# A change to a kernel

A Trainium2 kernel in Tile. Each change is traced through the code before it is run; then its result is given, and at the end why.

## The inputs

From the reference program:

~~~python
D_MODEL = 1024
BATCH = 1
SEQ = 512
DEPTH = 2
GRID_W = 64
CTX_LEN = 256
HEAD_DIM = 64
BRANCH_WIDTH = D_MODEL // 2
FOURIER_GROUP_DIM = 64
FOURIER_GROUPS = BRANCH_WIDTH // FOURIER_GROUP_DIM
CONV_WIDTH = BRANCH_WIDTH
CONV_KERNEL = 31
GQA_Q_HEADS = BRANCH_WIDTH // HEAD_DIM
GQA_GROUP = 4
GQA_KV_HEADS = GQA_Q_HEADS // GQA_GROUP
DIFF_QK_DIM = HEAD_DIM
DIFF_V_DIM = 2 * HEAD_DIM
DIFF_HEADS = BRANCH_WIDTH // DIFF_V_DIM
N_BRANCH = 4
FFN_HIDDEN = -(-8 * D_MODEL // (3 * 256)) * 256
ROPE_BASE = 10000.0
AXIS_ROT_DIM = HEAD_DIM // 2
Q_BLOCK = 128
EPS = 1e-6
LN_EPS = 1e-5
_IN_SIZES = (BRANCH_WIDTH,
             2 * CONV_WIDTH,
             GQA_Q_HEADS * HEAD_DIM,
             GQA_KV_HEADS * HEAD_DIM,
             GQA_KV_HEADS * HEAD_DIM,
             DIFF_HEADS * 2 * DIFF_QK_DIM,
             DIFF_HEADS * 2 * DIFF_QK_DIM,
             DIFF_HEADS * DIFF_V_DIM,
             N_BRANCH * D_MODEL)
IN_COLS = sum(_IN_SIZES)
~~~

The reference program's inputs, by name, type and shape:

~~~text
x: float32 [1, 512, 1024]
c: float32 [1, 1024]
ctx: float32 [1, 256, 1024]
c_ctx: float32 [1024]
w_ada: float32 [2, 1024, 6144]
b_ada: float32 [2, 6144]
norm_mix: float32 [2, 1024]
w_in: float32 [2, 1024, 7936]
w_four: float32 [2, 512, 1024]
conv_w: float32 [2, 31, 512]
conv_b: float32 [2, 512]
conv_ln_g: float32 [2, 512]
conv_ln_b: float32 [2, 512]
w_conv: float32 [2, 512, 1024]
q_norm: float32 [2, 64]
k_norm: float32 [2, 64]
w_gqa: float32 [2, 512, 1024]
lam_q1: float32 [2, 64]
lam_k1: float32 [2, 64]
lam_q2: float32 [2, 64]
lam_k2: float32 [2, 64]
diff_norm: float32 [2, 128]
w_diff: float32 [2, 512, 1024]
w_out: float32 [2, 1024, 1024]
norm_ffn: float32 [2, 1024]
w_ffn1: float32 [2, 1024, 2816]
w_ffn3: float32 [2, 1024, 2816]
w_ffn2: float32 [2, 2816, 1024]
final_norm: float32 [1024]
~~~

## The kernel

This version passes the check below. Parts that the changes do not touch are left out, as marked.

~~~python
import math
from contextlib import ExitStack
import numpy as np
import concourse.bass as bass
import concourse.tile as tile
from concourse import mybir
from concourse.masks import make_identity
from concourse._compat import with_exitstack
F32 = mybir.dt.float32
F32R = mybir.dt.float32r
AF = mybir.ActivationFunctionType
ALU = mybir.AluOpType
AX = mybir.AxisListType
PSUM = bass.MemoryType.PSUM
DRAM = bass.MemoryType.DRAM
P = 128
D = 1024
NC_ = D // P
X = 512
CT = 256
NTOK = X + CT
DEPTH = 2
FF = 2816
NF = FF // P
KT = 31
# ... lines 26 to 29 left out
CO = X + KT - 1
OFF_F, OFF_C, OFF_GQ, OFF_GK, OFF_GV, OFF_DQ, OFF_DK, OFF_DV, OFF_G = (
    0, 512, 1536, 2048, 2176, 2304, 2816, 3328, 3840)
def segs(lo, hi):
    out = []
    if lo < X:
        out.append((lo, min(hi, X), 0))
    if hi > X:
        out.append((max(lo, X), hi, 1))
    return out
@with_exitstack
def block_kernel(ctx: ExitStack, tc: tile.TileContext, x, c, ctx_in, c_ctx, w_ada, b_ada, norm_mix, w_in,
# ... lines 42 to 45 left out
    cp = ctx.enter_context(tc.tile_pool(name="cp", bufs=1))
    hp = ctx.enter_context(tc.tile_pool(name="hp", bufs=1))
    accp = ctx.enter_context(tc.tile_pool(name="accp", bufs=8))
    wp = ctx.enter_context(tc.tile_pool(name="wp", bufs=4))
    tp = ctx.enter_context(tc.tile_pool(name="tp", bufs=3))
    smp = ctx.enter_context(tc.tile_pool(name="smp", bufs=6))
    dp = ctx.enter_context(tc.tile_pool(name="dp", bufs=1, space=DRAM))
    def ttile(n=512, name="t"):
        t = tp.tile([P, 512], F32, tag="t", name=name)
        return t[:, :n]
# ... lines 56 to 67 left out
    cosT = cp.tile([P, X], F32, name="cosT")
    sinT = cp.tile([P, X], F32, name="sinT")
    cols = cp.tile([P, 4, P], F32, name="cols")
    sil = cp.tile([P, NC_, 32], F32, name="sil")
    neglam = cp.tile([P, DEPTH], F32, name="neglam")
    xd = dp.tile([NC_, P, NTOK], F32, name="xd")
    C_BADA, C_NM, C_NF = 0, 96, 112
    mods = {}
# ... lines 76 to 83 stand in the diff
                c0 = b * 2048 + j * 512
                nc.sync.dma_start(w, w_ada[l, k * P:(k + 1) * P, c0:c0 + 512])
                nc.tensor.matmul(pa[32 * j:32 * j + 32, :512], lhsT=sil[:, k, :], rhs=w,
                                 start=(k == 0), stop=(k == NC_ - 1), tile_position=(0, 32 * j))
# ... lines 88 to 94 stand in the diff
            mods[l] = cp.tile([P, 48, 2], F32, tag=f"mod{l}", name=f"mod{l}")
        m = mods[l]
        src = pt[:, :512].rearrange("p (q j r) -> p j q r", q=4, j=4, r=32)[:, :, :, 0:2]
        nc.vector.tensor_copy(m[:, b * 16:(b + 1) * 16, :].rearrange("p (j q) r -> p j q r", j=4), src)
        for r in range(2):
            nc.vector.tensor_add(m[:, b * 16:(b + 1) * 16, r], m[:, b * 16:(b + 1) * 16, r],
                                 cols[:, 0, C_BADA + 48 * l + 16 * b:C_BADA + 48 * l + 16 * (b + 1)])
        def fold(o, cn):
            for r in range(2):
                nc.vector.tensor_scalar(m[:, o:o + 8, r], m[:, o:o + 8, r], 1.0, None, op0=ALU.add)
                nc.vector.tensor_mul(m[:, o:o + 8, r], m[:, o:o + 8, r], cols[:, 0, cn + 8 * l:cn + 8 * l + 8])
        if b == 0:
            fold(8, C_NM)
        if b == 1:
            nc.vector.tensor_scalar(m[:, 16:24, :], m[:, 16:24, :], 0.5, None, op0=ALU.mult)
        if b == 2:
            fold(32, C_NF)
        yield
    xT = []
    with ExitStack() as st:
        ip = st.enter_context(tc.tile_pool(name="ip", bufs=1, reuse_waits="tile"))
        ps = st.enter_context(tc.tile_pool(name="ips", bufs=8, space=PSUM, reuse_waits="tile"))
        rows = [ip.tile([P, P], F32, name=f"rows{g}") for g in range(4)]
# ... lines 118 to 134 left out
        xrow = ip.tile([P, 6, D], F32, name="xrow")
        nc.scalar.dma_start(xrow[:, 0:4], x.rearrange("o (t p) d -> p (o t) d", p=P))
        nc.scalar.dma_start(xrow[:, 4:6], ctx_in.rearrange("o (t p) d -> p (o t) d", p=P))
        for g in (3, 0, 1, 2):
            pc = ps.tile([P, 512], F32, tag="T", name="pc")
# ... lines 140 to 142 left out
        th = smp.tile([P, 16], F32, tag="sil", name="th")
        nc.scalar.activation(th, cols[:, 3, 24:40], AF.Tanh, scale=0.5)
        nc.vector.tensor_scalar(th, th, 0.5, 0.5, op0=ALU.mult, op1=ALU.add)
        for r in range(2):
            nc.vector.tensor_mul(sil[:, :, r], th[:, 8 * r:8 * r + 8], cols[:, 3, 24 + 8 * r:32 + 8 * r])
        nc.vector.tensor_scalar(cols[:, 1:3, 0:4 * KT], cols[:, 1:3, 0:4 * KT], 0.5, None, op0=ALU.mult)
        nc.vector.tensor_scalar(cols[:, 3, 8:24], cols[:, 3, 8:24], 0.5, None, op0=ALU.mult)
        for l in range(DEPTH):
            li = 0.8 - 0.6 * math.exp(-0.3 * l)
            nc.vector.tensor_scalar(col(3, 40 + l), col(3, 40 + l), 1.0 - li, None, op0=ALU.mult)
        for cch in range(NC_):
            xc = accp.tile([P, NTOK], F32, tag="acc", name="xT")
            for lo, hi in ((0, 384), (384, 768)):
                pt = ps.tile([P, 512], F32, tag="T", name="ptx")
                for t in range(lo // P, hi // P):
# ... lines 158 to 164 stand in the diff
        lamv = ip.tile([P, 4, DEPTH, 64], F32, name="lamv")
        for i, v in enumerate((lam_q1, lam_k1, lam_q2, lam_k2)):
            nc.scalar.dma_start(lamv[:, i], v.unsqueeze(0).to_broadcast([P, DEPTH, 64]))
        lq = ip.tile([P, 2, DEPTH, 64], F32, name="lq")
        ls = ip.tile([P, 2, DEPTH], F32, name="ls")
        for i in range(2):
            nc.vector.tensor_mul(lq[:, i], lamv[:, 2 * i], lamv[:, 2 * i + 1])
        nc.vector.reduce_sum(ls, lq, axis=AX.X)
        nc.scalar.activation(ls, ls, AF.Exp)
        nc.vector.tensor_sub(neglam, ls[:, 1], ls[:, 0])
        for l in range(DEPTH):
            li = 0.8 - 0.6 * math.exp(-0.3 * l)
            nc.vector.tensor_scalar(neglam[:, l:l + 1], neglam[:, l:l + 1], -li, None, op0=ALU.add)
    def rstd(stat, n, scale, eps, name="r"):
        v = smp.tile([P, 16], F32, tag="var", name="var")
        nc.vector.tensor_scalar(v[:, :n], stat, scale, eps, op0=ALU.mult, op1=ALU.add)
# ... lines 181 to 187 stand in the diff
            if k == 0:
                nc.scalar.activation(acc, xs[k][:, lo:hi], AF.Square)
            else:
# ... lines 191 to 201 stand in the diff
            hn = ttile(hi - lo, "hn")
            nc.vector.tensor_mul(hn, xs[k][:, lo:hi], pb[:, :hi - lo])
            for a, b, rr in segs(lo, hi):
                nc.vector.tensor_scalar(hn[:, a - lo:b - lo], hn[:, a - lo:b - lo], mod[:, oA + k, rr:rr + 1],
                                        mod[:, oB + k, rr:rr + 1], op0=ALU.mult, op1=ALU.add)
            nc.scalar.copy(h[:, 0, k, lo:hi], hn)
            nc.vector.tensor_sub(h[:, 1, k, lo:hi], hn, h[:, 0, k, lo:hi])
    def wsplit(st, n):
        wh = wp.tile([P, 4, P], F32R, tag="wh", name="wh")
        nc.scalar.copy(wh[:, :n], st[:, :n])
        wl = wp.tile([P, 4, P], F32R, tag="wl", name="wl")
        nc.vector.tensor_sub(wl[:, :n], st[:, :n], wh[:, :n])
        return [(wh[:, i], wl[:, i]) for i in range(n)]
    def wload(W, r0, c0, nk):
        res = []
        for kb in range(0, nk, 4):
            n = min(4, nk - kb)
            s = wp.tile([P, 4, P], F32, tag="ws", name="ws", bufs=3)
            nc.sync.dma_start(s[:, :n], W[r0 + kb * P:r0 + (kb + n) * P, c0:c0 + P].rearrange("(c p) n -> p c n", p=P))
            res += wsplit(s, n)
        return res
    def wload_pair(W, j):
        res = []
        for kb in range(0, NC_, 4):
            s = wp.tile([P, 4, P], F32, tag="ws", name="ws", bufs=3)
            for a in range(2):
                c0 = OFF_GQ + 64 * (j + 4 * a)
                nc.sync.dma_start(s[:, :, 64 * a:64 * a + 64],
                                  W[kb * P:(kb + 4) * P, c0:c0 + 64].rearrange("(c p) n -> p c n", p=P))
            res += wsplit(s, 4)
        return res
    def wload_gqa(W, c0):
        s = wp.tile([P, 4, P], F32, tag="ws", name="ws", bufs=3)
        for a in range(2):
            nc.sync.dma_start(s[64 * a:64 * a + 64],
                              W[256 * a:256 * a + 256, c0:c0 + P].rearrange("(c p) n -> p c n", p=64))
# ... lines 238 to 245 left out
    for l in range(DEPTH):
        last = l == DEPTH - 1
        NT = X if last else NTOK
        nqt = NT // P
        halves = [(0, X)] if last else [(0, 384), (384, 768)]
        kvh = [(0, 384), (384, 768)]
# ... lines 252 to 258 stand in the diff
                for d in shape:
                    n *= d
                t = sp.tile([P, 2 * NTOK], dt, tag="s", name=name)
                v = t[:, :n]
                if len(shape) == 2:
                    v = v.rearrange("p (a b) -> p a b", a=shape[0])
                if len(shape) == 3:
                    v = v.rearrange("p (a b c) -> p a b c", a=shape[0], b=shape[1])
                return v
            def etile(n=NTOK, name="e"):
                t = sp.tile([P, NTOK], F32, tag="e", name=name, bufs=3)
                return t[:, :n]
# ... lines 271 to 282 stand in the diff
                return (lambda k: h[:, 0, k, lo:hi]), (lambda k: h[:, 1, k, lo:hi])
            def gt_tile(n):
                t = sp.tile([P, halves[0][1]], F32, tag="g", name="tg", bufs=2)
                return t[:, :n]
            def unit(ws, lo, hi):
# ... lines 288 to 290 left out
            r52 = [(0, X)] if last else [(0, X), (X, NTOK)]
            NU = X + KT - 1 if last else UB
            NA = X if last else AB
            def utile(n, name):
                return sp.tile([P, NU], F32, tag="u", name=name, bufs=5)[:, :n]
            ubw = [(0, 15), (15 + X, 15 + X + 15)]
            if not last:
                ubw = [(0, 15), (15 + X, CO + 15), (CO + 15 + CT, UB)]
            ub, ca = [], []
            for cch in range(4):
# ... lines 301 to 305 left out
                for lo, hi in r52:
                    pg = unit(wg, lo, hi)
                    tg = ttile(hi - lo, "tg")
                    nc.scalar.activation(tg, pg, AF.Tanh, scale=0.5)
                    pa = unit(wa, lo, hi)
                    uo = 15 + lo if lo < X else CO + 15 + lo - X
                    nc.vector.scalar_tensor_tensor(u[:, uo:uo + hi - lo], tg, 1.0, pa, op0=ALU.add, op1=ALU.mult)
                ub.append(u)
            def conv_taps():
                for cch in range(4):
                    a = utile(NA, "ca")
                    for t in range(KT):
                        u = ub[cch][:, t:t + NA]
                        w = cols[:, cw, 4 * t + cch:4 * t + cch + 1]
                        if t == 0:
                            nc.vector.tensor_scalar(a, u, w, col(3, 4 * l + cch), op0=ALU.mult, op1=ALU.add)
                        else:
                            nc.vector.scalar_tensor_tensor(a, u, w, a, op0=ALU.mult, op1=ALU.add)
                    ca.append(a)
            NR = 384 if not last else 256
            zs = stile([4, NR], name="zs")
            zd = stile([4, NR], name="zd")
            zm = smp.tile([P, 4, 2], F32, tag="zm", name="zm", bufs=1)
            dft = [stile([2, X], name="dft") for _ in range(2)]
# ... lines 330 to 373 left out
            for cch in range(4):
# ... lines 375 to 381 left out
                if not last:
                    po = bank()
                    for kt in range(4, 6):
                        nc.tensor.matmul(po[:, :CT], lhsT=us[kt // 3][:, kt % 3, cch * P:(cch + 1) * P],
                                         rhs=dftb[:, 1 + kt - 4], start=(kt == 4), stop=(kt == 5))
                    nc.scalar.copy(y[:, 0, X:], po[:, :CT])
                    nc.vector.tensor_sub(y[:, 1, X:], po[:, :CT], y[:, 0, X:])
                yhl.append(y)
            macc = []
            def gate_units(b, yh):
                res = []
                for n in range(NC_):
                    box = {}
                    for hi_, (lo, hi) in enumerate(halves):
                        def f(n=n, lo=lo, hi=hi, hi_=hi_, box=box):
                            if hi_ == 0:
# ... lines 398 to 402 left out
                                if b == 0:
                                    macc.append(accp.tile([P, NTOK], F32, tag="acc", name="macc"))
                            pg = unit(box["g"], lo, hi)
                            tg = gt_tile(hi - lo)
                            nc.scalar.activation(tg, pg, AF.Tanh, scale=0.5)
# ... lines 408 to 410 left out
                            if b == 0:
                                nc.vector.scalar_tensor_tensor(m, tg, 1.0, py, op0=ALU.add, op1=ALU.mult)
                            else:
                                nc.vector.scalar_tensor_tensor(tg, tg, 1.0, py, op0=ALU.add, op1=ALU.mult)
                                nc.vector.tensor_add(m, m, tg)
                        res.append(f)
                return res
            four_units = gate_units(0, yhl)
            def rot_rope(src, o):
                rot = ttile(X, "rot")
                for bl in range(4):
                    nc.gpsimd.dma_start(rot[bl * 32:bl * 32 + 32], src[(bl ^ 1) * 32:(bl ^ 1) * 32 + 32, :X])
                nc.vector.tensor_mul(rot, rot, sinT)
                nc.vector.tensor_mul(src[:, :X], src[:, :X], cosT)
                nc.vector.tensor_add(o[:, :X], src[:, :X], rot)
            def split(src, n, name):
                y = stile([2, NTOK], F32R, name)
# ... lines 428 to 433 stand in the diff
                pst = bank()
                for lo, hi in hs:
                    pu = unit(ws, lo, hi)
                    sq = ttile(hi - lo, "sq")
                    nc.scalar.activation(sq, pu, AF.Square)
                    nc.scalar.activation(e[:, lo:hi], pu, AF.Copy, scale=gcol)
                    for t in range(lo // P, hi // P):
                        nc.tensor.matmul(pst[:, 2 * t:2 * t + 2], lhsT=sq[:, t * P - lo:(t + 1) * P - lo], rhs=half2,
# ... lines 442 to 444 left out
                r = rstd(pst[:, :2 * nt], 2 * nt, 1.0 / 64, EPS)
                if isq:
                    rq = smp.tile([P, 12], F32, tag="rq", name="rq", bufs=2)
                    nc.vector.tensor_scalar(rq[:, :2 * nt], r[:, :2 * nt], 0.125, None, op0=ALU.mult)
                    return e, rq
                for lo, hi in hs:
                    pr = bank()
                    for t in range(lo // P, hi // P):
                        for a in range(2):
                            nc.tensor.matmul(pr[64 * a:64 * a + 64, t * P - lo:(t + 1) * P - lo],
# ... lines 455 to 461 stand in the diff
                    nc.scalar.copy(e[:, lo:hi], unit(ws, lo, hi))
                for a, b in ((0, 4), (4, 6)):
                    pv = bank()
# ... lines 465 to 485 stand in the diff
                    b = min(nkt, a + 4)
                    pb = bank()
                    for t in range(a, b):
                        nc.tensor.transpose(pb[:, (t - a) * P:(t - a + 1) * P], e[:, t * P:(t + 1) * P], ident)
                    src = pb[:, :(b - a) * P].rearrange("p (t q) -> p t q", q=P)
                    nc.scalar.copy(pt[:, 0, a:b], src)
                    nc.vector.tensor_sub(pt[:, 1, a:b], src, pt[:, 0, a:b])
                return pt
            def krange(t):
                return (0, NTOK) if t < 4 else (X, CT)
            yc = []
            def conv_ln():
                chs = ca
                accs = [etile(name="cs")]
                rr = [(0, X, 0)] if last else [(0, X, 0), (X, NTOK, CO)]
                s = accs[0]
                for a, b, o in rr:
                    nc.vector.tensor_add(s[:, a:b], chs[0][:, o:o + b - a], chs[1][:, o:o + b - a])
                    for i in (2, 3):
                        nc.vector.tensor_add(s[:, a:b], s[:, a:b], chs[i][:, o:o + b - a])
                vs = etile(name="vs")
                for a, b, o in rr:
                    pm = bank()
                    nc.tensor.matmul(pm[:, :b - a], lhsT=mean1.to_broadcast([P, P]), rhs=s[:, a:b], start=True, stop=True)
                    for i in range(4):
                        nc.vector.tensor_sub(chs[i][:, o:o + b - a], chs[i][:, o:o + b - a], pm[:, :b - a])
                        if i == 0:
                            nc.scalar.activation(vs[:, a:b], chs[i][:, o:o + b - a], AF.Square)
                        else:
                            q = ttile(b - a, "csq")
                            nc.scalar.activation(q, chs[i][:, o:o + b - a], AF.Square)
                            nc.vector.tensor_add(vs[:, a:b], vs[:, a:b], q)
                    pst = bank()
                    nt = (b - a) // P
                    for t in range(nt):
                        nc.tensor.matmul(pst[:, t:t + 1], lhsT=vs[:, a + t * P:a + (t + 1) * P], rhs=ones2[:, 0:1],
                                         start=True, stop=True)
                    r = rstd(pst[:, :nt], nt, 1.0 / 512, LN_EPS)
                    pr = bank()
                    for t in range(nt):
                        nc.tensor.transpose(pr[:, t * P:(t + 1) * P], r[:, t:t + 1].to_broadcast([P, P]), ident)
                    for i in range(4):
# ... lines 528 to 540 stand in the diff
            kg = qk_gqa(wload(w_in[l], 0, OFF_GK, NC_), kvh, col(3, 44 + l), False)
            vg = stile([6, 2, P], F32R, "vg")
            def store_vg(pv, a, b):
                src = pv.rearrange("p (t g d) -> p t g d", g=2, d=64)
                nc.scalar.copy(vg[:, a:b, :, 0:64], src)
# ... lines 546 to 552 stand in the diff
                def __init__(self, units, steps):
                    self.u, self.n, self.steps, self.i, self.d = units, len(units), steps, 0, 0
                def step(self):
                    self.i += 1
                    want = self.n * self.i // self.steps
                    while self.d < want:
                        self.u[self.d]()
# ... lines 560 to 602 stand in the diff
                n = hs[-1][1]
                ws = wload(w_in[l], 0, c0, NC_)
                e = etile(name="qkd")
# ... lines 606 to 612 stand in the diff
                v = stile([2, 6, P], F32R, "vd")
                def store_vd(pv, a, b, v=v):
                    src = pv.rearrange("p (t d) -> p t d", d=P)
                    nc.scalar.copy(v[:, 0, a:b], src)
                    nc.vector.tensor_sub(v[:, 1, a:b], src, v[:, 0, a:b])
                v_tok(wload(w_in[l], 0, OFF_DV + hd * P, NC_), store_vd)
                o = ytile("yd")
# ... lines 620 to 634 stand in the diff
                    pt = transp(es[0], nk // P)
                    if t % 4 == 0:
# ... lines 637 to 644 stand in the diff
                    if t % 4 == 3 or t == nqt - 1:
                        lo = (t // 4) * 512
                        n = (t + 1) * P - lo
                        nc.scalar.copy(o[:, lo:lo + n], pvs[:, :n])
                    fill.step()
                for lo, hi in halves:
                    sq = ttile(hi - lo, "osq")
                    nc.scalar.activation(sq, o[:, lo:hi], AF.Square)
                    nt = (hi - lo) // P
                    pst = bank()
                    for t in range(nt):
                        nc.tensor.matmul(pst[:, t:t + 1], lhsT=sq[:, t * P:(t + 1) * P], rhs=ones2[:, 0:1],
                                         start=True, stop=True)
                    r = rstd(pst[:, :nt], nt, 1.0 / P, EPS)
                    pr = bank()
                    for t in range(nt):
# ... lines 661 to 671 stand in the diff
                    for _ in range(2):
                        if ada:
                            try:
# ... lines 675 to 681 stand in the diff
            gp = st.enter_context(tc.tile_pool(name="gp", bufs=14, reuse_waits="tile"))
# ... lines 683 to 688 stand in the diff
            for n in range(NC_):
                mg.append(gp.tile([P, 2, NTOK], F32R, tag="g", name="mg"))
            for lo, hi in oh:
                for n in range(NC_):
                    nc.scalar.copy(mg[n][:, 0, lo:hi], macc[n][:, lo:hi])
                    nc.vector.tensor_sub(mg[n][:, 1, lo:hi], macc[n][:, lo:hi], mg[n][:, 0, lo:hi])
            for n in range(NC_):
                xc = accp.tile([P, NTOK], F32, tag="acc", name="xT")
                nc.gpsimd.dma_start(xc[:, :NT], xd[n, :, :NT])
                xT.append(xc)
            def resid(pu, n, lo, hi, og):
                for a, b, rr in segs(lo, hi):
                    nc.vector.scalar_tensor_tensor(xT[n][:, a:b], pu[:, a - lo:b - lo], mod[:, og + n, rr:rr + 1],
                                                   xT[n][:, a:b], op0=ALU.mult, op1=ALU.add)
            h = hp.tile([P, 2, NC_, NTOK], F32R, tag="h", name="h")
            for lo, hi in oh:
                for n in range(NC_):
                    ws = wload(w_out[l], 0, n * P, NC_)
# ... lines 707 to 717 stand in the diff
                for lo, hi in rngs:
                    p1 = fbank()[:, :hi - lo]
                    mm3(p1, w1, lambda k: h[:, 0, k, lo:hi], lambda k: h[:, 1, k, lo:hi])
                    t = gp.tile([P, 512], F32, tag="tf", name="tf", bufs=2)[:, :hi - lo]
                    nc.scalar.activation(t, p1, AF.Silu)
# ... lines 723 to 725 left out
                    nc.scalar.copy(g[:, 0, lo:hi], t)
                    nc.vector.tensor_sub(g[:, 1, lo:hi], t, g[:, 0, lo:hi])
            groups = [list(range(0, 8)), list(range(8, 15)), list(range(15, 22))]
            for gi, grp_ in enumerate(groups):
                gt = []
                for f in grp_:
                    gt.append(gp.tile([P, 2, NTOK], F32R, tag="g", name="g"))
                todo = [([f], halves) for f in grp_]
                if gi == 0 and last:
# ... lines 735 to 737 left out
                for fs, rngs in todo:
                    for f in fs:
                        ffn_up(f, gt[f - grp_[0]], rngs)
                    for _ in range(2):
                        if ada:
                            try:
                                next(ada[0])
                            except StopIteration:
                                ada.pop(0)
# ... lines 747 to 754 left out
            if last:
                gb = gp.tile([P, 2 * NTOK], F32, tag="g", name="gb")[:, :D]
                nc.gpsimd.dma_start(gb, final_norm.unsqueeze(0).to_broadcast([P, D]))
                for lo, hi in oh:
                    nt = (hi - lo) // P
                    acc = ttile(hi - lo, "nacc")
                    for k in range(NC_):
                        if k == 0:
                            nc.scalar.activation(acc, xT[k][:, lo:hi], AF.Square)
# ... lines 764 to 767 left out
                    pst = fbank()
# ... lines 769 to 772 left out
                    for t in range(nt):
                        ot = gp.tile([P, 2 * NTOK], F32, tag="g", name="ot")
                        for q in range(2):
                            pt = fbank()
# ... lines 777 to 785 left out
    row = (tok // 64).astype(np.float32)
# ... lines 787 to 798 left out
        lo = -np.sin(a)
        lo[0] = 1.0 - 2.0 * (np.arange(L) % 2)
# ... lines 801 to 811 left out
def kernel(**inputs):
# ... lines 813 to 817 left out
    for name in _INS + _CONSTS:
        a = np.ascontiguousarray(consts[name] if name in consts else inputs[name])
        arrays[f"in_{name}_dram"] = a
        args.append(nc.dram_tensor(f"in_{name}_dram", a.shape, mybir.dt.from_np(a.dtype), kind="ExternalInput").ap())
    for i, (shape, dtype) in enumerate(_OUTS):
        args.append(nc.dram_tensor(f"out_{i}_dram", shape, mybir.dt.from_np(np.dtype(dtype)), kind="ExternalOutput").ap())
# ... lines 824 to 827 left out
~~~

## The check

Each version is built for the chip and then run in the instruction-level simulator with its race detector on. The run must end, and the outputs must be finite and agree with the reference within bounds. A version can fail by a data race, a semaphore race, a deadlock, NaN or inf, wrong values, a read of memory that it has not written, or a refusal by the build. The simulator fills memory that was never written with NaN and refuses most reads of bytes that still belong to an earlier tile. Tile gives a tile its slot at its first write; tiles of one tag take their slots in the order in which the code first writes them, while other ready work may be reordered; a deadlock over slots is found when the kernel is built. The race detector takes semaphore waits and drains, with what follows from them, as order. Queue order serves between TensorE's matmuls and transposes, except in the row-tile case below; on another engine it does not order a compute instruction's write after an earlier compute instruction's read, whatever the distance. It also counts as data races, when nothing orders them, two engines on one PSUM bank and 32-partition quadrant, reads included; two matmuls from different row tiles of one tiling mode into one bank and quadrant; and two Pool instructions in which different Q7 cores both read or both write the same 16 partitions, the cores being counted from each operand's start partition. A wait on an engine's compute instruction covers its earlier compute instructions. Most reads of SBUF or PSUM bytes last written under another tensor's name are refused, padding included.

## Change 1, to the kernel above

~~~diff
--- before.py
+++ after.py
@@ -76,8 +76,8 @@
     def col(g, i):
         return cols[:, g, i:i + 1]
     psx = ctx.enter_context(ExitStack())
-    def ada_steps(l, b, pool, tag, shape, wtile, pkw={}):
-        pa = pool.tile(shape, F32, tag=tag, name="pa", **pkw)
+    def ada_steps(l, b, ptile, wtile):
+        pa = ptile()
         for k in range(NC_):
             for j in range(4):
                 w = wtile()
@@ -88,7 +88,7 @@
             yield
         row = ttile(name="adarow")
         nc.vector.tensor_copy(row, pa[:, :512])
-        pt = pool.tile(shape, F32, tag=tag, name="pat", **pkw)
+        pt = ptile()
         for q in range(4):
             nc.tensor.transpose(pt[:, q * P:(q + 1) * P], row[:, q * P:(q + 1) * P], ident)
         if b == 0:
@@ -158,7 +158,7 @@
                     nc.tensor.transpose(pt[:, t * P - lo:(t + 1) * P - lo], xrow[:, t, cch * P:(cch + 1) * P], ident)
                 nc.scalar.copy(xc[:, lo:hi], pt[:, :384])
             xT.append(xc)
-        for _ in ada_steps(0, 0, ps, "T", [P, 512], lambda: ip.tile([P, 512], F32, tag="wada", name="wada", bufs=16)):
+        for _ in ada_steps(0, 0, lambda: ps.tile([P, 512], F32, tag="T", name="pa"), lambda: ip.tile([P, 512], F32, tag="wada", name="wada", bufs=16)):
             pass
         nc.scalar.dma_start(cosT, t_cos)
         nc.scalar.dma_start(sinT, t_sin)
@@ -181,7 +181,7 @@
         r = smp.tile([P, 16], F32, tag="rst", name=name)
         nc.gpsimd.tensor_tensor(r[:, :n], v[:, :n], mhalf[:, :n], op=ALU.pow)
         return r
-    def norm_range(pool, xs, h, mod, oA, oB, lo, hi):
+    def norm_range(bank, xs, h, mod, oA, oB, lo, hi):
         nt = (hi - lo) // P
         acc = ttile(hi - lo, "nacc")
         for k in range(NC_):
@@ -191,11 +191,11 @@
                 sq = ttile(hi - lo, "nsq")
                 nc.scalar.activation(sq, xs[k][:, lo:hi], AF.Square)
                 nc.vector.tensor_add(acc, acc, sq)
-        pst = pool.tile([P, 512], F32, tag="T", name="pst")
+        pst = bank()
         for t in range(nt):
             nc.tensor.matmul(pst[:, t:t + 1], lhsT=acc[:, t * P:(t + 1) * P], rhs=ones2[:, 0:1], start=True, stop=True)
         r = rstd(pst[:, :nt], nt, 1.0 / D, EPS)
-        pb = pool.tile([P, 512], F32, tag="T", name="pb")
+        pb = bank()
         for t in range(nt):
             nc.tensor.transpose(pb[:, t * P:(t + 1) * P], r[:, t:t + 1].to_broadcast([P, P]), ident)
         for k in range(NC_):
@@ -252,7 +252,7 @@
         mod = mods[l]
         cw = 1 + l
         with ExitStack() as st:
-            sp = st.enter_context(tc.tile_pool(name="sp", bufs=10 if last else 9, reuse_waits="tile"))
+            sp = st.enter_context(tc.tile_pool(name="sp", bufs=10, reuse_waits="tile"))
             pp = st.enter_context(tc.tile_pool(name="pp", bufs=1, space=PSUM, reuse_waits="tile"))
             def stile(shape, dt=F32, name="s"):
                 n = 1
@@ -271,12 +271,12 @@
             def fbank():
                 return pp.tile([P, 512], F32, tag="f", name="pf", bufs=2)
             def bank():
-                return pp.tile([P, 512], F32, tag="T", name="pT")
+                return pp.tile([P, 512], F32, tag="T", name="pT", bufs=2)
             def sbank():
-                return pp.tile([P, 1024], F32, tag="S", name="pS", bufs=2)
+                return pp.tile([P, 2, NTOK], F32, tag="S", name="pS", bufs=1)
             h = hp.tile([P, 2, NC_, NTOK], F32R, tag="h", name="h")
             for lo, hi in ((0, X), (X, NTOK)):
-                norm_range(pp, xT, h, mod, 8, 0, lo, hi)
+                norm_range(bank, xT, h, mod, 8, 0, lo, hi)
             for k in range(NC_):
                 nc.gpsimd.dma_start(xd[k, :, :NT], xT[k][:, :NT])
             def hh(lo, hi):
@@ -428,6 +428,22 @@
                 nc.scalar.copy(y[:, 0, :n], src[:, :n])
                 nc.vector.tensor_sub(y[:, 1, :n], src[:, :n], y[:, 0, :n])
                 return y
+            def split_q(e, n):
+                y = stile([2, NTOK], F32R, "qhl")
+                for a in range(2):
+                    p0, p1 = slice(64 * a, 64 * a + 64), slice(64 - 64 * a, 128 - 64 * a)
+                    nc.scalar.copy(y[p0, a, :n], e[p0, :n])
+                    nc.vector.tensor_sub(y[p1, a, :n], e[p0, :n], y[p0, a, :n])
+                return y
+            def split_k(e):
+                ys = [stile([2, NTOK], F32R, "khl") for _ in range(2)]
+                for a in range(2):
+                    p0, p1 = slice(64 * a, 64 * a + 64), slice(64 - 64 * a, 128 - 64 * a)
+                    nc.scalar.copy(ys[0][p0, a], e[p0])
+                    nc.vector.tensor_sub(ys[1][p0, a], e[p0], ys[0][p0, a])
+                    for y in ys:
+                        nc.gpsimd.dma_start(y[p1, a], y[p0, a])
+                return ys
             def qk_gqa(ws, hs, gcol, isq):
                 n = hs[-1][1]
                 e = sp.tile([P, NT], F32, tag="qe", name="qe", bufs=1) if isq else etile(name="ke")
@@ -455,7 +471,7 @@
                                              lhsT=r[:, 2 * t + a:2 * t + a + 1].to_broadcast([P, 64]), rhs=ident,
                                              start=True, stop=True)
                     nc.vector.tensor_mul(e[:, lo:hi], e[:, lo:hi], pr[:, :hi - lo])
-                return split(e, n, "khl")
+                return split_k(e)
             def v_tok(ws, store):
                 e = etile(name="vf")
                 for lo, hi in kvh:
@@ -465,21 +481,34 @@
                     for t in range(a, b):
                         nc.tensor.transpose(pv[:, (t - a) * P:(t - a + 1) * P], e[:, t * P:(t + 1) * P], ident)
                     store(pv[:, :(b - a) * P], a, b)
-            def softmax_exp(S, nk, scale, nm, e, ssum):
-                nc.vector.reduce_max(nm, S[:, :nk], axis=AX.X, negate=True)
+            def scores(q, k, t, ko, nk):
+                S = sbank()
+                for a in range(2):
+                    cuts = [0, 512, NTOK] if a == 0 else [0, 256, NTOK]
+                    for c0, c1 in zip(cuts, cuts[1:]):
+                        c1 = min(c1, nk)
+                        if c0 >= c1:
+                            continue
+                        for i in range(2):
+                            nc.tensor.matmul(S[:, a, c0:c1], lhsT=q[:, a, t * P:(t + 1) * P],
+                                             rhs=k[i][:, a, ko + c0:ko + c1], start=(i == 0), stop=(i == 1))
+                return S
+            def softmax_exp(S, nk, scale):
+                nm = smp.tile([P, 2], F32, tag="nm", name="nm")
+                ss = smp.tile([P, 2], F32, tag="ss", name="ss")
+                nc.vector.reduce_max(nm, S[:, :, :nk], axis=AX.X, negate=True)
                 if isinstance(scale, float):
                     nc.vector.tensor_scalar(nm, nm, scale, None, op0=ALU.mult)
                 else:
                     nc.vector.tensor_mul(nm, nm, scale)
-                nc.scalar.activation(e, S[:, :nk], AF.Exp, bias=nm, scale=scale, accum_out=ssum)
-            def scores(q, k, a, t, ko, nk):
-                S = sbank()
-                for c0 in range(0, nk, 512):
-                    c1 = min(nk, c0 + 512)
-                    for i, (qi, ki) in enumerate(((0, 0), (1, 0), (0, 1))):
-                        nc.tensor.matmul(S[:, c0:c1], lhsT=q[64 * a:64 * a + 64, qi, t * P:(t + 1) * P],
-                                         rhs=k[64 * a:64 * a + 64, ki, ko + c0:ko + c1], start=(i == 0), stop=(i == 2))
-                return S
+                es = []
+                for a in range(2):
+                    e = etile(nk, "e")
+                    sc = scale if isinstance(scale, float) else scale[:, a:a + 1]
+                    nc.scalar.activation(e, S[:, a, :nk], AF.Exp, bias=nm[:, a:a + 1], scale=sc, accum_out=ss[:, a:a + 1])
+                    es.append(e)
+                nc.vector.reciprocal(ss, ss)
+                return es, ss
             def transp(e, nkt):
                 pt = stile([2, 6, P], F32R, "pt")
                 for a in range(0, nkt, 4):
@@ -528,13 +557,18 @@
                         v = chs[i][:, o:o + b - a]
                         nc.vector.tensor_mul(v, v, pr[:, :b - a])
                 for i in range(4):
-                    y = stile([2, NTOK], F32R, "yc")
                     for a, b, o in rr:
                         v = chs[i][:, o:o + b - a]
                         nc.scalar.activation(v, v, AF.Identity, scale=col(3, 8 + 4 * l + i), bias=col(3, 16 + 4 * l + i))
                         t = ttile(b - a, "ct")
                         nc.scalar.activation(t, v, AF.Tanh)
                         nc.vector.scalar_tensor_tensor(v, t, 1.0, v, op0=ALU.add, op1=ALU.mult)
+            def conv_split():
+                rr = [(0, X, 0)] if last else [(0, X, 0), (X, NTOK, CO)]
+                for i in range(4):
+                    y = stile([2, NTOK], F32R, "yc")
+                    for a, b, o in rr:
+                        v = ca[i][:, o:o + b - a]
                         nc.scalar.copy(y[:, 0, a:b], v)
                         nc.vector.tensor_sub(y[:, 1, a:b], v, y[:, 0, a:b])
                     yc.append(y)
@@ -546,7 +580,25 @@
                 nc.vector.tensor_sub(vg[:, a:b, :, 64:128], src, vg[:, a:b, :, 0:64])
             v_tok(wload(w_in[l], 0, OFF_GV, NC_), store_vg)
             def ytile(name):
-                return sp.tile([P, NT], F32, tag="y", name=name, bufs=4)
+                return sp.tile([P, NT], F32, tag="y", name=name, bufs=4 if last else 2)
+            def park(ys, name):
+                if last:
+                    return
+                for i in range(2):
+                    if i < len(ys) and not isinstance(ys[i], tuple):
+                        d = dp.tile([P, NTOK], F32, name=f"{name}{i}")
+                        nc.gpsimd.dma_start(d, ys[i])
+                        ys[i] = (d,)
+            def unpark(ys, name):
+                res = [None] * 4
+                for i in (2, 3, 0, 1):
+                    y = ys[i]
+                    if isinstance(y, tuple):
+                        t = ytile(name)
+                        nc.gpsimd.dma_start(t, y[0])
+                        y = t
+                    res[i] = split(y, NT, name)
+                return res
             def proj_q(j):
                 return qk_gqa(wload_pair(w_in[l], j), halves, col(3, 42 + l), True)
             class Filler:
@@ -560,43 +612,41 @@
                         self.d += 1
             yg = []
             qn = proj_q(0)
-            fill = Filler(four_units, 8 * nqt)
+            fill = Filler(four_units, 4 * nqt)
             for j in range(4):
                 qe, rq = qn
-                q = split(qe, NT, "qhl")
+                q = split_q(qe, NT)
                 y = ytile("yg")
                 yg.append(y)
-                for a in range(2):
-                    pvs = {}
-                    for t in range(nqt):
-                        ko, nk = krange(t)
-                        S = scores(q, kg, a, t, ko, nk)
-                        nm = smp.tile([P, 1], F32, tag="nm", name="nm")
-                        ss = smp.tile([P, 1], F32, tag="ss", name="ss")
-                        e = etile(nk, "eg")
-                        softmax_exp(S, nk, rq[:, 2 * t + a:2 * t + a + 1], nm, e, ss)
-                        nc.vector.reciprocal(ss, ss)
-                        nc.vector.tensor_scalar(e, e, ss, None, op0=ALU.mult)
-                        pt = transp(e, nk // P)
-                        if t % 4 == 0:
-                            pvs = pp.tile([P, 512], F32, tag="pv", name="pv", bufs=1)
-                        k0 = ko // P
-                        nkt_ = nk // P
-                        for kt in range(nkt_):
-                            for w in range(2):
-                                nc.tensor.matmul(pvs[:, (t % 4) * P:(t % 4 + 1) * P], lhsT=vg[:, k0 + kt, a],
-                                                 rhs=pt[:, w, kt], start=(kt == 0 and w == 0),
-                                                 stop=(kt == nkt_ - 1 and w == 1))
-                        if t % 4 == 3 or t == nqt - 1:
-                            lo = (t // 4) * 512
-                            n = (t + 1) * P - lo
-                            tb = ttile(n, "pvb")
-                            nc.scalar.copy(tb[0:64], pvs[64:128, :n])
-                            nc.vector.tensor_add(y[64 * a:64 * a + 64, lo:lo + n], tb[0:64], pvs[0:64, :n])
-                        fill.step()
-                    if a == 0 and j < 3:
+                for t in range(nqt):
+                    ko, nk = krange(t)
+                    S = scores(q, kg, t, ko, nk)
+                    es, ss = softmax_exp(S, nk, rq[:, 2 * t:2 * t + 2])
+                    if t % 2 == 0:
+                        pvs = pp.tile([P, 512], F32, tag="pv", name="pv", bufs=1)
+                    k0, nkt_ = ko // P, nk // P
+                    for a in range(2):
+                        nc.vector.tensor_scalar(es[a], es[a], ss[:, a:a + 1], None, op0=ALU.mult)
+                        pt = transp(es[a], nkt_)
+                        c0 = a * 256 + (t % 2) * P
+                        for w in range(2):
+                            for kt in range(nkt_):
+                                nc.tensor.matmul(pvs[:, c0:c0 + P], lhsT=vg[:, k0 + kt, a], rhs=pt[:, w, kt],
+                                                 start=(kt == 0 and w == 0), stop=(kt == nkt_ - 1 and w == 1))
+                    if t % 2 == 1:
+                        lo = (t - 1) * P
+                        tb = ttile(512, "pvb")
+                        nc.scalar.copy(tb[0:64], pvs[64:128])
+                        for a in range(2):
+                            nc.vector.tensor_add(y[64 * a:64 * a + 64, lo:lo + 256], tb[0:64, 256 * a:256 * a + 256],
+                                                 pvs[0:64, 256 * a:256 * a + 256])
+                    fill.step()
+                    if t == 1 and j < 3:
                         qn = proj_q(j + 1)
-            ygh = [split(y, NT, "ygh") for y in yg]
+                park(yg, "ygd")
+            conv_taps()
+            conv_ln()
+            ygh = unpark(yg, "ygh")
             yd = []
             fill = Filler(gate_units(2, ygh), 4 * nqt)
             def qk_diff(c0, hs):
@@ -606,7 +656,7 @@
                 for lo, hi in hs:
                     nc.scalar.copy(e[:, lo:hi], unit(ws, lo, hi))
                 rot_rope(e, e)
-                return split(e, n, "qkd")
+                return split_k(e) if hs is kvh else split_q(e, n)
             for hd in range(4):
                 k = qk_diff(OFF_DK + hd * P, kvh)
                 q = qk_diff(OFF_DQ + hd * P, halves)
@@ -620,15 +670,8 @@
                 yd.append(o)
                 for t in range(nqt):
                     ko, nk = krange(t)
-                    es = []
-                    ss = smp.tile([P, 2], F32, tag="ss2", name="ss2")
-                    for a in range(2):
-                        S = scores(q, k, a, t, ko, nk)
-                        nm = smp.tile([P, 1], F32, tag="nm", name="nm")
-                        e = etile(nk, "ed")
-                        softmax_exp(S, nk, 0.125, nm, e, ss[:, a:a + 1])
-                        es.append(e)
-                    nc.vector.reciprocal(ss, ss)
+                    S = scores(q, k, t, ko, nk)
+                    es, ss = softmax_exp(S, nk, 0.125)
                     nc.vector.tensor_mul(ss[:, 1:2], ss[:, 1:2], neglam[:, l:l + 1])
                     nc.scalar.activation(es[1], es[1], AF.Copy, scale=ss[:, 1:2])
                     nc.vector.scalar_tensor_tensor(es[0], es[0], ss[:, 0:1], es[1], op0=ALU.mult, op1=ALU.add)
@@ -637,8 +680,8 @@
                         pvs = pp.tile([P, 512], F32, tag="pv", name="pv", bufs=1)
                     k0 = ko // P
                     nkt_ = nk // P
-                    for kt in range(nkt_):
-                        for i, (vi, pi) in enumerate(((0, 0), (0, 1), (1, 0))):
+                    for i, (vi, pi) in enumerate(((0, 0), (1, 0), (0, 1))):
+                        for kt in range(nkt_):
                             nc.tensor.matmul(pvs[:, (t % 4) * P:(t % 4 + 1) * P], lhsT=v[:, vi, k0 + kt],
                                              rhs=pt[:, pi, kt], start=(kt == 0 and i == 0),
                                              stop=(kt == nkt_ - 1 and i == 2))
@@ -661,11 +704,11 @@
                         nc.tensor.transpose(pr[:, t * P:(t + 1) * P], r[:, t:t + 1].to_broadcast([P, P]), ident)
                     nc.vector.scalar_tensor_tensor(o[:, lo:hi], o[:, lo:hi], col(3, 40 + l),
                                                    pr[:, :hi - lo], op0=ALU.mult, op1=ALU.mult)
-            conv_taps()
-            conv_ln()
+                park(yd, "ydd")
+            conv_split()
             ada = []
             if l == 0:
-                ada = [ada_steps(0, b, pp, "S", [P, 1024], lambda: etile(512, "wada"), {"bufs": 2}) for b in (1, 2)]
+                ada = [ada_steps(0, b, lambda: sbank().rearrange("p a b -> p (a b)"), lambda: etile(512, "wada")) for b in (1, 2)]
             def dense(units):
                 for f in units:
                     f()
@@ -675,7 +718,7 @@
                                 next(ada[0])
                             except StopIteration:
                                 ada.pop(0)
-            ydh = [split(y, NT, "ydh") for y in yd]
+            ydh = unpark(yd, "ydh")
             dense(gate_units(1, yc))
             dense(gate_units(3, ydh))
         with ExitStack() as st:
@@ -683,6 +726,8 @@
             pf = st.enter_context(tc.tile_pool(name="pf", bufs=1, space=PSUM, reuse_waits="tile"))
             def fbank():
                 return pf.tile([P, 512], F32, tag="f", name="pf", bufs=5)
+            def tbank():
+                return pf.tile([P, 512], F32, tag="T", name="pT", bufs=2)
             mg = []
             xT = []
             oh = [(0, 256), (256, 512)] if last else [(0, X), (X, NTOK)]
@@ -707,11 +752,11 @@
                     pu = fbank()[:, :hi - lo]
                     mm3(pu, ws, lambda k: mg[k][:, 0, lo:hi], lambda k: mg[k][:, 1, lo:hi])
                     resid(pu, n, lo, hi, 16)
-                norm_range(pf, xT, h, mod, 32, 24, lo, hi)
+                norm_range(tbank, xT, h, mod, 32, 24, lo, hi)
             ada = []
             if not last:
-                ada = [ada_steps(l + 1, b, pf, "ada", [P, 512],
-                                 lambda: gp.tile([P, 512], F32, tag="wada", name="wada", bufs=4), {"bufs": 1}) for b in range(3)]
+                ada = [ada_steps(l + 1, b, lambda: pf.tile([P, 512], F32, tag="ada", name="pa"),
+                                 lambda: gp.tile([P, 512], F32, tag="wada", name="wada", bufs=4)) for b in range(3)]
             def ffn_up(f, g, rngs):
                 w1 = wload(w_ffn1[l], 0, f * P, NC_)
                 w3 = wload(w_ffn3[l], 0, f * P, NC_)
~~~

### Trace

1. Hunks in order.
 - `ada_steps` takes `ptile`, called twice.
 - The set-up call passes a lambda on `ps` tag "T".
 - `norm_range` takes a bank function.
 - `sp` goes to bufs 10 in both layers.
 - `bank` has 2 bufs; `sbank` becomes `[P, 2, NTOK]` with 1 buf.
 - `split_q` and `split_k` are new.
 - `scores` and `softmax_exp` handle both heads.
 - `conv_split` is cut out of `conv_ln`.
 - `ytile` has 2 bufs in layer 0; `park` and `unpark` go through DRAM.
 - The GQA loop is fused over `a`; `conv_taps` and `conv_ln` move ahead of the differential heads.
 - The PV matmuls are reordered.
 - `ada` takes banks from `sbank`, and later from `pf`; `tbank` is new.

2. PSUM in `pp`. Tag f has 2 banks, T has 2, pv has 1. One S tile is 2*768*4 = 6144 bytes, 3 banks. The sum is 8, exactly full. Before it was 2+1+4+1 = 8, so no hidden tag can have stood beside them. In `pf`: f 5, T 2, ada 1, sum 8 over the printed tags. Before it was 7; whether a left-out line holds another tag is not shown.

3. SBUF. In layer 0, tag s gains one tile of 6144 bytes, and tag y drops from 4 to 2 tiles of 768*4 = 3072 bytes, also 6144. The net is zero. In layer 1, s was 10 already and y stays 4. In `smp`, "nm" and "ss" become [P, 2] and "ss2" goes away.

4. Does any matmul in `scores` cross a bank? For a=0 the columns are 0:512 (bank 0) and 512:768 (bank 1). For a=1 the flat base is 768: cut 0:256 is 768:1024 (bank 1, second half), and 256:768 is 1024:1536 (bank 2). None crosses. Bank 1 holds two groups; the a=1 `start` clears its bits after the a=0 group's `stop`, and the Trainium skill's PSUM page says that only bits are cleared, not data. At t=4, nk=256: a=0 writes 0:256 and a=1 writes 768:1024; the other cuts hit `if c0 >= c1: continue`. `S[:, :, :nk]` reads just those columns, so nothing unwritten is read.

5. Is the arithmetic right? `split_q` puts hi of head a in `y[p0, a]` and lo in `y[p1, a]`. For a=1, p0 is 64:128 and p1 is 0:64. `split_k` puts hi in `ys[0][p0, a]` and lo in `ys[1][p0, a]`, then copies each to p1. Contracting over 128 partitions with `k[0]` gives (qhi+qlo)·khi, and with `k[1]` gives (qhi+qlo)·klo. That is the former three products plus lo·lo. All 128 partitions of `[:, a]` are written: columns :NT for q, all 768 for k, whose `e` is written over `kvh`.

6. Operand legality. `nc.vector.tensor_sub(y[p1, a, :n], e[p0, :n], y[p0, a, :n])` has both inputs starting on one quadrant, so the skill's Vector hang condition does not arise. Only the output starts elsewhere, as in the earlier `y[64 * a:64 * a + 64, ...]` add. The new DMAs in `split_k` have F32R on both sides; the skill's DMA page counts a float32r destination as a cast, which only the GpSimd queue may do, and `nc.gpsimd.dma_start` is that queue. The values are already rounded, so the cast leaves them alone. Source and destination are disjoint partitions of one tile, and Tile orders the copy after its writer.

7. Softmax. `reduce_max` turns [P, 2, nk] into [P, 2]; `rq[:, 2 * t:2 * t + 2]` matches `pst[:, 2 * t:2 * t + 2]`, column 2t+a. Each head has its own bias, scale and `accum_out` column, and the reciprocal follows both. Tag e has 3 slots and es takes 2. At t+1 the second needs es[0] or es[1] of t, whose last readers come earlier. S with one slot waits for both exps of t, which need no later S. No cycle forms.

8. PV in GQA. t=0 writes columns 0:128 and 256:384, t=1 writes 128:256 and 384:512, each group closed before the next opens. At t odd all 512 are written, `tb` takes the lo-V rows, and y gets `lo:lo+256` from `256 * a`. t=1, 3, 5 fill 768; with nqt=4, t=1, 3 fill 512. y is complete. In the differential heads start falls on i=0, kt=0 and stop on i=2, last kt, with the same three pairs.

9. Next-query projection at t==1. `qe` has one slot; qe of j was last read by `split_q` before t=0. `rq` has two: j's and j+1's. At j+1, t=1, the third needs j's, whose last reader is behind it. `fill` gets 4*nqt steps, one per (j, t), so every unit runs by the end.

10. Tag s, ten slots. In GQA: yhl 4, kg 2, vg 1, q 1, pt 1, sum 9. The next q takes the spare or the slot of a dead pt. In the differential heads: ygh 4, k 2, q 1, v 1, pt 1, sum 9. The next head's two k tiles come after every earlier pt in code order, and the old k, q and v die first. Later yc 4 plus ydh 4 make 8. With the old nine slots the count would have been tight; ten suffice.

11. Tag y in layer 0, two slots. yg0 is parked after j=0 and yg1 after j=1; yg2 and yg3 take their places. `unpark` goes 2, 3, 0, 1: `split` of yg2 frees a slot for the reload of yg0, and yg3's for yg1. yd0 follows them. No cycle.

12. Could `ygd0` and `ygd1` share one tag, since both are assigned to `d` with bufs=1? The names are distinct, and `rows = [ip.tile([P, P], F32, name=f"rows{g}") for g in range(4)]` in a bufs=1 pool is four tiles told apart by explicit name alone. That fits a tag taken from the name. `park` returns at once in layer 1, so no name recurs.

13. Convolution. ub holds 4 of 5 u slots; ca0 takes the fifth, each later ca the slot of a spent ub. After `conv_ln` the results stay in ca, and no further u tile is made before `conv_split` reads `ca[i][:, o:o + b - a]`, the range written in place. `conv_split` precedes `gate_units(1, yc)`. Its e tiles cs and vs number two.

14. `ada` in layer 0: `sbank().rearrange(...)` is [P, 1536], of which :512 is used. pa is read by the row copy before pt is first written, so one slot serves. No scores come later in that layer. `hs is kvh` separates k from q, as `halves` is a separate list in layer 0 too. Whether a tile object itself carries `rearrange` is not shown; slices do.

15. Weighing. No fault followed from the printed lines. Remaining doubts are the default tag of the DRAM tiles, a tile's own `rearrange`, and left-out users of the reshaped banks. The riskiest new access is the read of `k[i][:, a]` over all 128 partitions, closed by `nc.gpsimd.dma_start(y[p1, a], y[p0, a])`. The forecast is a pass.

Verdict before the run: it passes the check (chance of passing: 77 in 100).

### Result

The version passed the check.

## Why change 1 passed

A near version failed with a data race:

~~~text
PsumBankConflict: PSUM bank conflict (core 0): PE WRITE(pS_1763) and the earlier PE WRITE(pS_1763) both use PSUM bank 5, partitions 0-31, and nothing orders them: the earlier instruction is PE instruction #972 and engine PE is only synchronized with PE instructions through #942. PSUM collision: two Tensor Engine matmuls from different row tiles (stationary operands at SBUF partitions 0 and 64, tiling mode 64x128) write the same PSUM bank quadrant (partitions 0-127 and 0-127) without ordering. The PE array runs different row tiles of one tiling mode concurrently; on trn2 this is NRT error 1004 (PSUM_COLLISION) at 4 or more fp32 columns per matmul and silently wrong sums at 1-2 columns.
[cut]
~~~

From that version to this one (the hunks that bear on the fault; 5 others are left out):

~~~diff
--- before.py
+++ after.py
@@ -429,4 +429,20 @@
                 nc.vector.tensor_sub(y[:, 1, :n], src[:, :n], y[:, 0, :n])
                 return y
+            def split_q(e, n):
+                y = stile([2, NTOK], F32R, "qhl")
+                for a in range(2):
+                    p0, p1 = slice(64 * a, 64 * a + 64), slice(64 - 64 * a, 128 - 64 * a)
+                    nc.scalar.copy(y[p0, a, :n], e[p0, :n])
+                    nc.vector.tensor_sub(y[p1, a, :n], e[p0, :n], y[p0, a, :n])
+                return y
+            def split_k(e):
+                ys = [stile([2, NTOK], F32R, "khl") for _ in range(2)]
+                for a in range(2):
+                    p0, p1 = slice(64 * a, 64 * a + 64), slice(64 - 64 * a, 128 - 64 * a)
+                    nc.scalar.copy(ys[0][p0, a], e[p0])
+                    nc.vector.tensor_sub(ys[1][p0, a], e[p0], ys[0][p0, a])
+                    for y in ys:
+                        nc.gpsimd.dma_start(y[p1, a], y[p0, a])
+                return ys
             def qk_gqa(ws, hs, gcol, isq):
                 n = hs[-1][1]
@@ -456,5 +472,5 @@
                                              start=True, stop=True)
                     nc.vector.tensor_mul(e[:, lo:hi], e[:, lo:hi], pr[:, :hi - lo])
-                return split(e, n, "khl")
+                return split_k(e)
             def v_tok(ws, store):
                 e = etile(name="vf")
@@ -474,8 +490,7 @@
                         if c0 >= c1:
                             continue
-                        for i, (qi, ki) in enumerate(((0, 0), (1, 0), (0, 1))):
-                            nc.tensor.matmul(S[:, a, c0:c1], lhsT=q[64 * a:64 * a + 64, qi, t * P:(t + 1) * P],
-                                             rhs=k[64 * a:64 * a + 64, ki, ko + c0:ko + c1],
-                                             start=(i == 0), stop=(i == 2))
+                        for i in range(2):
+                            nc.tensor.matmul(S[:, a, c0:c1], lhsT=q[:, a, t * P:(t + 1) * P],
+                                             rhs=k[i][:, a, ko + c0:ko + c1], start=(i == 0), stop=(i == 1))
                 return S
             def softmax_exp(S, nk, scale):
@@ -583,5 +616,5 @@
             for j in range(4):
                 qe, rq = qn
-                q = split(qe, NT, "qhl")
+                q = split_q(qe, NT)
                 y = ytile("yg")
                 yg.append(y)
@@ -623,5 +657,5 @@
                     nc.scalar.copy(e[:, lo:hi], unit(ws, lo, hi))
                 rot_rope(e, e)
-                return split(e, n, "qkd")
+                return split_k(e) if hs is kvh else split_q(e, n)
             for hd in range(4):
                 k = qk_diff(OFF_DK + hd * P, kvh)
~~~

The easiest place to break is the shared middle bank of S. One `[P, 2, NTOK]` tile is 6144 bytes, three banks. Head 0's columns 512:768 and head 1's cut 0:256 (flat 768:1024) fall in the same bank and on the same 128 partitions.

In the near version `scores` multiplied `q[64 * a:64 * a + 64, ...]` by `k[64 * a:64 * a + 64, ...]`, so the heads ran as row tiles at SBUF partitions 0 and 64. The message reports just that: both writes are to pS_1763 in bank 5, tiling mode 64x128, with PE instruction #972 earlier and PE synchronized only through #942. It gives no columns; the middle-bank pair is the likely one.

This version uses `lhsT=q[:, a, t * P:(t + 1) * P]` and `rhs=k[i][:, a, ...]`. Every score matmul contracts 128 partitions from partition 0, so there is one row tile and queue order serves. `split_q`, `split_k` and its `nc.gpsimd.dma_start(y[p1, a], y[p0, a])` fill all 128 partitions.

The rule stands in the check, the message and the PSUM page. The kernel before the change also had 64-row tiles, but each head took its own two-bank `sbank()` tile.

On a chip. No chip run of this version is shown, and a pass in the simulator leaves that open.

The trace in hindsight. Step 4 found that "Bank 1 holds two groups" but tested only the `has_written` bits and column bounds, not which row tile each group comes from. Step 5 supplies the deciding fact, "Contracting over 128 partitions", for arithmetic only, so the real risk was closed without being named. The counts hold: 8 banks in `pp`, net zero SBUF, nine live s tiles in each attention loop.

Step 12 inferred separate tags for `ygd0` and `ygd1` from the `rows` tiles, and step 14 left a tile's own `rearrange` open. The pass settles the second for the build, along with the doubt about left-out users of the banks.

To carry over. When two matmul groups that had separate PSUM tiles are packed into one, find the banks they share and check the SBUF start partition and row count of each group's operands: different row tiles of one tiling mode in one bank and quadrant collide when nothing orders them, while full 128-row contractions are kept apart by queue order.
